# A change to a kernel

A Trainium2 kernel in raw Bass. Each change is traced through the code before it is run; then its result is given, and at the end why.

## The inputs

From the reference program:

~~~python
D_MODEL = 1024
BATCH = 1
SEQ = 256
DEPTH = 2
N_BRANCH = 4
ROPE_THETA = 500000.0
NORM_EPS = 1e-6
NEG_INF = -1e30
QBLOCK = 128
MAX_POS_OFFSET = 1024
A_GROUPS = 4
A_GROUP_DIM = 64
A_WIDTH = A_GROUPS * A_GROUP_DIM
A_CHUNK = 128
B_HEADS = 4
B_HEAD_DIM = 64
B_WIDTH = B_HEADS * B_HEAD_DIM
B_ROT_DIM = B_HEAD_DIM // 4
MOBA_BLOCK = 256
MOBA_TOPK = 3
MOBA_QCHUNK = 64
C_HEADS = 4
C_Q_RANK = 192
C_KV_RANK = 128
C_NOPE_DIM = 64
C_ROPE_DIM = 32
C_V_DIM = 64
C_QK_DIM = C_NOPE_DIM + C_ROPE_DIM
C_WIDTH = C_HEADS * C_V_DIM
D_WIDTH = 256
D_CONV = 31
FFN_DIM = 2816
N_EXPERTS = 8
TOP_K = 2
EXPERT_DIM = 1408
EXPERT_ROWS = 512
N_DENSE = (DEPTH + 1) // 2
N_MOE = DEPTH // 2
GATE_COLS = N_BRANCH * D_MODEL
A_COLS = 2 * A_WIDTH
B_COLS = 3 * B_WIDTH
C_COLS = C_Q_RANK + C_KV_RANK + C_ROPE_DIM
D_COLS = 2 * D_WIDTH
IN_COLS = GATE_COLS + A_COLS + B_COLS + C_COLS + D_COLS
kernel_name = 'hybrid_gated_gmlp_moba_mla_conv_moe_trunk'
~~~

The reference program's inputs, by name, type and shape:

~~~text
x: float32 [1, 256, 1024]
positions: int32 [1, 256]
attn_norm: float32 [2, 1024]
ffn_norm: float32 [2, 1024]
w_in: float32 [2, 1024, 6240]
a_ln_g: float32 [2, 256]
a_ln_b: float32 [2, 256]
a_ws: float32 [2, 4, 128, 128]
a_bs: float32 [2, 4, 128]
b_qn: float32 [2, 64]
b_kn: float32 [2, 64]
c_cq_norm: float32 [2, 192]
c_ckv_norm: float32 [2, 128]
c_w_uq: float32 [2, 192, 384]
c_w_ukv: float32 [2, 128, 512]
c_qn: float32 [2, 96]
c_kn: float32 [2, 96]
d_conv_w: float32 [2, 31, 256]
d_conv_b: float32 [2, 256]
d_ln_g: float32 [2, 256]
d_ln_b: float32 [2, 256]
w_branch: float32 [2, 4, 256, 1024]
w_out: float32 [2, 1024, 1024]
ffn_w_gate: float32 [1, 1024, 2816]
ffn_w_up: float32 [1, 1024, 2816]
ffn_w_down: float32 [1, 2816, 1024]
moe_router: float32 [1, 1024, 8]
moe_router_b: float32 [1, 8]
moe_w_gate: float32 [1, 8, 1024, 1408]
moe_w_up: float32 [1, 8, 1024, 1408]
moe_w_down: float32 [1, 8, 1408, 1024]
~~~

## The kernel

This version passes the check below. Parts that the changes do not touch are left out, as marked.

~~~python
from contextlib import ExitStack
import numpy as np
import concourse.bass as bass
from concourse import mybir
F32 = mybir.dt.float32
F32R = mybir.dt.float32r
I32 = mybir.dt.int32
U32 = mybir.dt.uint32
ALU = mybir.AluOpType
ACT = mybir.ActivationFunctionType
AX_X = mybir.AxisListType.X
P = 128
D = 1024
T = 256
MT = T // P
KD = D // P
DEPTH = 2
NB = 4
BW = 256
HEADS = 4
HD = 64
B_ROT = 16
CQ, CKV, CR = 192, 128, 32
C_QK = HD + CR
D_CONV = 31
FFN = 2816
NE = 8
EDIM = 1408
GATES = NB * D
# ... lines 30 to 39 left out
PIECE = 2048
HALF = PIECE // 2
RING = 3
ERING = 6
CHUNK_ORDER = [2, 3, 1, 4, 0]
WIDTHS = [min(512, REST - 512 * c) for c in range(5)]
MIX_PIECES = 33
FSTEP = 256
FSTEPS = FFN // FSTEP
FFN_BASE = MIX_PIECES
MOE_BASE = 2 * MIX_PIECES + 3 * FSTEPS
ESTEPS = [256] * 5 + [128]
PASS_PIECES = 18
SLOTS = 128
PASSES = 12
ORDER = [("g", 0), ("u", 0)]
# ... lines 56 to 61 stand in the diff
          'moe_w_gate', 'moe_w_up', 'moe_w_down']
N_PARAM = 17
def build_trunk(nc, a, out):
    with ExitStack() as ctx:
        base = (nc.sbuf_base + 63) // 64 * 64
        top = [base]
        def place(name, shape, dt=F32):
            n = 4 * int(np.prod(shape[1:]))
            t = nc.alloc_sbuf_tensor_at(name, shape, dt, offset=top[0])
            top[0] += (n + 31) // 32 * 32
            return t
        x = place("x", [P, MT, D])
        h = place("h", [P, MT * D])
        hTh = place("hTh", [P, KD, T], F32R)
        hTl = place("hTl", [P, KD, T], F32R)
# ... lines 77 to 79 left out
        gain = place("gain", [P, D])
        ident = place("ident", [P, P])
# ... lines 82 to 86 left out
        eps = place("eps", [P, 1])
        wr = place("wr", [P, KD, NE])
        rbias = place("rbias", [P, NE])
        wrh = place("wrh", [P, KD, NE], F32R)
        wrl = place("wrl", [P, KD, NE], F32R)
# ... lines 92 to 100 left out
        ssum = place("ssum", [P, MT])
        rstd = place("rstd", [P, 2, MT])
        stat = place("stat", [P, 64])
        shared = top[0]
        gates = place("gates", [P, MT, GATES])
# ... lines 106 to 109 left out
        oTh = place("oTh", [P, NB, 2, T], F32R)
        oTl = place("oTl", [P, NB, 2, T], F32R)
# ... lines 112 to 127 left out
        end = top[0]
        top[0] = shared
        sig = place("sig", [P, MT, FSTEP])
        act = place("act", [P, MT, FSTEP])
        aTh = [place(f"aTh{i}", [P, 2, T], F32R) for i in range(2)]
        aTl = [place(f"aTl{i}", [P, 2, T], F32R) for i in range(2)]
        ering = ring + [place(f"ring{i}", [P, PIECE]) for i in range(RING, ERING)]
        htokh = place("htokh", [P, MT, D], F32R)
        htokl = place("htokl", [P, MT, D], F32R)
        xgh = place("xgh", [P, KD, P], F32R)
        xgl = place("xgl", [P, KD, P], F32R)
# ... lines 139 to 142 left out
        pickT = place("pickT", [P, T], F32R)
# ... lines 144 to 149 stand in the diff
        wtop = place("wtop", [P, MT, 2])
# ... lines 151 to 158 left out
        eprod = place("eprod", [P, 3, NE])
        eidf = place("eidf", [P, PASSES])
# ... lines 161 to 167 stand in the diff
        probs = h[:, 0:HEADS * 384].rearrange("p (h k) -> p h k", h=HEADS)
# ... lines 169 to 172 left out
        bank = [ctx.enter_context(nc.psum_tensor(f"bank{i}", [P, 512], F32)) for i in range(8)]
        def sem(name):
            return ctx.enter_context(nc.semaphore(name))
        x_in = [sem(f"x_in{m}") for m in range(MT)]
        pos_in, iota_ready = sem("pos_in"), sem("iota_ready")
        out_done = sem("out_done")
        raw_in = [sem(f"raw_in{i}") for i in range(ERING)]
        hi_done, lo_done, w_used = sem("hi_done"), sem("lo_done"), sem("w_used")
        const_ready = sem("const_ready")
        pool_seq, dve_seq, act_seq = sem("pool_seq"), sem("dve_seq"), sem("act_seq")
        gain_in, gain_free = sem("gain_in"), sem("gain_free")
# ... lines 184 to 190 stand in the diff
        ang_ready, trig_ready = sem("ang_ready"), sem("trig_ready")
# ... lines 192 to 210 left out
        br_ev = sem("br_ev")
        zpad_ready = sem("zpad_ready")
        m0_done = sem("m0_done")
        yT_mm, yT_hi, yT_lo = sem("yT_mm"), sem("yT_hi"), sem("yT_lo")
        sig_ready, act_ready = sem("sig_ready"), sem("act_ready")
# ... lines 216 to 223 stand in the diff
        wslot_ready, diff_ready = sem("wslot_ready"), sem("diff_ready")
# ... lines 225 to 229 left out
        class Piece:
            def __init__(self, first, i=0, per_round=0, experts=False):
                self.number = first + per_round * i
                self.first = first
                if experts:
# ... lines 235 to 241 stand in the diff
                    self.slot = first % RING
                    self.landed = 16 * (per_round // RING) * i + 16 * (first // RING + 1)
                    self.raw = ring[self.slot]
                    self.depth = RING
            def part(self, hf):
                return (2 * self.first + hf) % 4
        def split_hi(eng, pc, n=HALF):
            eng.wait_ge(raw_in[pc.slot], pc.landed)
            for hf in range(2):
                if pc.first >= 2:
                    eng.wait_ge(w_used, 2 * pc.number + hf - 3)
                nc.scalar.copy(whi[pc.part(hf)][:, 0:n], pc.raw[:, hf * n:(hf + 1) * n]).then_inc(hi_done, 1)
        def split_lo(eng, pc, n=HALF):
            for hf in range(2):
                eng.wait_ge(hi_done, 2 * pc.number + hf + 1)
                q = pc.part(hf)
                nc.vector.tensor_tensor(wlo[q][:, 0:n], pc.raw[:, hf * n:(hf + 1) * n],
                                        whi[q][:, 0:n].bitcast(F32), ALU.subtract).then_inc(lo_done, 1)
        def w_half(eng, pc, hf, n, cols):
            eng.wait_ge(lo_done, 2 * pc.number + hf + 1)
            q = pc.part(hf)
            return (whi[q][:, 0:n].rearrange("p (k c) -> p k c", c=cols),
                    wlo[q][:, 0:n].rearrange("p (k c) -> p k c", c=cols))
        def mm3(o, sh, sl, wh, wl, start, stop):
            nc.tensor.matmul(o, sh, wh, start=start, stop=False)
            nc.tensor.matmul(o, sh, wl, start=False, stop=False)
            return nc.tensor.matmul(o, sl, wh, start=False, stop=stop)
        def mixer_pieces(l):
            b = (MIX_PIECES + 3 * FSTEPS) * l
            return [Piece(b + i) for i in range(MIX_PIECES)]
        def after_mixer(l, j):
            return Piece(FFN_BASE + j) if l == 0 else Piece(MOE_BASE + j, 0, PASS_PIECES, experts=True)
# ... lines 274 to 286 left out
        n_chunk = 13
        block = ctx.enter_context(nc.Block())
        @block.sync
        def _(sp):
            for m in range(MT):
                sp.dma_start(x[:, m, :], a['x'][0, P * m:P * (m + 1), :]).then_inc(x_in[m], 16)
# ... lines 293 to 300 stand in the diff
                for ci in range(n_chunk):
                    c0, n = chunk_cols(ci)
                    slots = chunk_pieces(ci)
                    kk = KD // len(slots)
# ... lines 305 to 311 stand in the diff
# ... lines 312 to 331 left out
            def expert_stream(p, e):
                sp.wait_ge(lo_done, 2 * MOE_BASE)
                for j, (kind, s) in enumerate(ORDER):
                    n = ESTEPS[s]
                    pc = Piece(MOE_BASE + j, p, PASS_PIECES, experts=True)
                    if j == RING:
                        sp.wait_ge(layer_done, 2)
# ... lines 339 to 344 stand in the diff
            with sp.Fori(0, NE - 1) as p:
                expert_stream(p, p)
            sp.wait_ge(tab_ready, 1)
# ... lines 348 to 417 left out
# ... lines 418 to 427 stand in the diff
                pe.wait_ge(param_in, 16 * N_PARAM * (l + 1))
                pe.wait_ge(hT_lo, 8 * l + 4)
# ... lines 430 to 539 left out
            def d_mean(l, src, ready, done, b):
                pe.wait_ge(ready, l + 1)
                for c in range(2):
# ... lines 543 to 559 stand in the diff
                        last.then_inc(m0_done, 1)
            def mixer(l):
# ... lines 562 to 579 left out
                def small(s):
# ... lines 581 to 606 left out
                    if s == 23:
# ... lines 608 to 638 stand in the diff
                        for m in range(MT):
                            t = slice(P * m, P * (m + 1))
                            for c in range(2):
                                last = mm3(bank[2 * m + c][:, :], hTh[:, k, t], hTl[:, k, t],
# ... lines 643 to 652 stand in the diff
                        for m in range(tiles):
                            t = slice(P * m, P * (m + 1))
                            last = mm3(out_bank(m)[:, col:col + n], st_h[:, k, t], st_l[:, k, t], wh[:, j, :],
# ... lines 656 to 667 stand in the diff
# ... lines 668 to 691 left out
                with pe.Fori(0, 3) as it:
                    for r in range(2):
                        body(2 * it + 3 + r, (3 + r) % 2, FFN_BASE + 8 + 3 * r, it, 6)
# ... lines 695 to 711 stand in the diff
# ... lines 712 to 714 left out
                nc.tensor.matmul(bank[6][:, 16:24], ones[:, :], mem[1], start=False, stop=True).then_inc(rank_mm, 1)
# ... lines 716 to 741 left out
            def expert_pass(p, before=None):
                first = before is None
                pe.wait_ge(gat_lo, 2 * p + 2)
                def down(s, pc):
# ... lines 746 to 749 left out
                    for hf in range(2):
                        wh, wl = w_half(pe, pc, hf, nk * D // 2, 512)
                        for c in range(nk):
                            k, cc = (hf, c) if nk == 2 else (0, hf)
# ... lines 754 to 759 stand in the diff
                        last = nc.tensor.transpose(bank[4][:, P * k:P * (k + 1)], act[:, 0, P * k:P * (k + 1)],
                                                   ident[:, :])
                    last.then_inc(e_aT_mm, 1)
                for j, (kind, s) in enumerate(ORDER):
# ... lines 764 to 766 left out
                    if kind == "d":
# ... lines 768 to 770 left out
# ... lines 771 to 777 stand in the diff
# ... lines 778 to 798 left out
        def _(act_e):
            own = [0]
            def link(ins):
# ... lines 802 to 825 stand in the diff
# ... lines 826 to 838 left out
            def gate_sigmoid(l, n):
                act_e.wait_ge(prj_ev, n_chunk * l + 5 + 2 * (n + 1))
                for m in range(MT):
                    g = gates[:, m, D * n:D * (n + 1)]
                    nc.scalar.activation(g, g, ACT.Sigmoid).then_inc(gate_sig, 1)
            def mixer(l):
                pcs = mixer_pieces(l)
                last_of = {chunk_pieces(ci)[-1]: ci for ci in range(n_chunk)}
# ... lines 847 to 861 stand in the diff
                        act_e.wait_ge(cms, l + 1)
                        nc.scalar.activation(stat[:, 16:18], stat[:, 16:18], ACT.Sqrt, bias=eps[:, 0:1], scale=1.0 / CQ)
                        nc.scalar.activation(stat[:, 18:20], stat[:, 18:20], ACT.Sqrt, bias=eps[:, 0:1],
                                             scale=1.0 / CKV).then_inc(cms_root, 1)
# ... lines 866 to 917 left out
                    if s == 24:
                        act_e.wait_ge(dvar_mm, l + 1)
                        nc.scalar.activation(dsd, bank[5][:, 0:T], ACT.Sqrt, bias=eps[:, 0:1]).then_inc(dms_root, 1)
                        act_e.wait_ge(dlin_ready, l + 1)
                        nc.scalar.activation(zpad[:, :, 0:T], dxc[:, :, :], ACT.Sigmoid).then_inc(dsig_ready, 1)
                        gate_sigmoid(l, 2)
                    if s == 25:
# ... lines 925 to 942 stand in the diff
                                   bank[6 + par][:, :].rearrange("p (k t) -> p k t", t=T)).then_inc(aT_hi, 1)
                def body(i, par, first, it, per, ahead=True):
# ... lines 945 to 948 left out
# ... lines 949 to 954 stand in the diff
                with act_e.Fori(0, 4) as it:
                    for r in range(2):
# ... lines 957 to 963 stand in the diff
# ... lines 964 to 998 left out
            def rows_upper(q):
                act_e.wait_ge(w_used, 2 * (MOE_BASE + PASS_PIECES) + 2 * PASS_PIECES * q)
                act_e.wait_ge(wslot_ready, q + 1)
                for c in range(2):
# ... lines 1003 to 1024 stand in the diff
            expert_pass(0)
            act_e.wait_ge(tab_ready, 1)
# ... lines 1027 to 1031 left out
        def _(dve):
            own = [0]
            def link(ins):
                own[0] += 1
# ... lines 1036 to 1061 stand in the diff
                c2 = float(np.float32(np.round((two_pi - c1) * 2 ** 21) / 2 ** 21))
# ... lines 1063 to 1251 left out
            def d_finish(l):
# ... lines 1253 to 1259 left out
                dve.wait_ge(dsig_ready, l + 1)
# ... lines 1261 to 1300 stand in the diff
# ... lines 1301 to 1343 left out
                    if s == 26:
# ... lines 1345 to 1367 stand in the diff
                                    aTh[par][:, :, :].bitcast(F32), ALU.subtract).then_inc(aT_lo, 1)
                def body(i, par, first, it, per, ahead=True):
# ... lines 1370 to 1372 left out
# ... lines 1373 to 1378 stand in the diff
# ... lines 1379 to 1381 left out
                body(9, 1, FFN_BASE + 26, 0, 0)
# ... lines 1383 to 1390 stand in the diff
                V.memset(tab[:, :, :], 0.0)
# ... lines 1392 to 1404 stand in the diff
# ... lines 1405 to 1412 left out
                for s in range(2):
                    for m in range(MT):
# ... lines 1415 to 1420 stand in the diff
# ... lines 1421 to 1505 left out
            def rows_lower(q):
                for c in range(2):
                    dve.wait_ge(y_hi, 2 * q + c + 1)
                    o = slice(512 * c, 512 * (c + 1))
                    V.scalar_tensor_tensor(out=yl[:, o], in0=bank[c][:, :], scalar=wslot[:, 0:1],
                                           in1=yh[:, o].bitcast(F32), op0=ALU.mult, op1=ALU.subtract).then_inc(y_lo, 1)
            def scattered(q, m):
                for c in range(2):
# ... lines 1514 to 1533 stand in the diff
            expert_pass(0)
            dve.wait_ge(tab_ready, 1)
# ... lines 1536 to 1554 left out
~~~

## The check

Each version is built for the chip and then run in the instruction-level simulator with its race detector on. The run must end, and the outputs must be finite and agree with the reference within bounds. A version can fail by a data race, a semaphore race, a deadlock, NaN or inf, wrong values, a read of memory that it has not written, or a refusal by the build. The simulator fills memory that was never written with NaN and refuses most reads of bytes that still belong to an earlier tile. The race detector takes semaphore waits and drains, with what follows from them, as order. Queue order serves between TensorE's matmuls and transposes, except in the row-tile case below; on another engine it does not order a compute instruction's write after an earlier compute instruction's read, whatever the distance. It also counts as data races, when nothing orders them, two engines on one PSUM bank and 32-partition quadrant, reads included; two matmuls from different row tiles of one tiling mode into one bank and quadrant; and two Pool instructions in which different Q7 cores both read or both write the same 16 partitions, the cores being counted from each operand's start partition. A wait on an engine's compute instruction covers its earlier compute instructions. Most reads of SBUF or PSUM bytes last written under another tensor's name are refused, padding included.

## Change 1, to the kernel above

~~~diff
--- before.py
+++ after.py
@@ -56,6 +56,7 @@
 for _s in range(1, 6):
     ORDER += [("g", _s), ("u", _s), ("d", _s - 1)]
 ORDER += [("d", 5)]
+PAIRED = [j for j, (_k, _s) in enumerate(ORDER) if _s == 5 and _k != "d"]
 INPUTS = ['x', 'positions', 'attn_norm', 'ffn_norm', 'w_in', 'a_ln_g', 'a_ln_b', 'a_ws', 'a_bs', 'b_qn', 'b_kn',
           'c_cq_norm', 'c_ckv_norm', 'c_w_uq', 'c_w_ukv', 'c_qn', 'c_kn', 'd_conv_w', 'd_conv_b', 'd_ln_g',
           'd_ln_b', 'w_branch', 'w_out', 'ffn_w_gate', 'ffn_w_up', 'ffn_w_down', 'moe_router', 'moe_router_b',
@@ -144,6 +145,7 @@
         wcol = place("wcol", [P, MT])
         wslot = place("wslot", [P, 1])
         lg = place("lg", [P, MT, NE])
+        lgT = place("lgT", [P, T])
         top8 = place("top8", [P, MT, 8])
         idx8 = place("idx8", [P, MT, 8], U32)
         idxf = place("idxf", [P, MT, 2])
@@ -161,7 +163,9 @@
         eidi = place("eidi", [P, PASSES], I32)
         lastf = place("lastf", [P, 1])
         lasti = place("lasti", [P, 1], I32)
+        squares = place("squares", [P, MT, D])
         top[0] = max(end, top[0])
+        print("mixer end", end, "moe end", top[0], "base", shared)
         assert top[0] <= nc.sbuf_usable_end, (top[0], nc.sbuf_usable_end)
         hm = h[:, :].rearrange("p (m d) -> p m d", m=MT)
         scr0, scr1 = h[:, 0:D], h[:, D:2 * D]
@@ -184,7 +188,7 @@
         param_in = sem("param_in")
         layer_done = sem("layer_done")
         x_new = sem("x_new")
-        rms_sum, rms_root, h_ready = sem("rms_sum"), sem("rms_root"), sem("h_ready")
+        rms_root, rstd_ready, h_ready = sem("rms_root"), sem("rstd_ready"), sem("h_ready")
         hT_mm, hT_hi, hT_lo = sem("hT_mm"), sem("hT_hi"), sem("hT_lo")
         prj_ev = sem("prj_ev")
         wprep_mm, wprep_ev = sem("wprep_mm"), sem("wprep_ev")
@@ -216,8 +220,8 @@
         aT_mm, aT_hi, aT_lo = sem("aT_mm"), sem("aT_hi"), sem("aT_lo")
         router_in, tok_hi, tok_lo, wr_hi, wr_lo = (sem("router_in"), sem("tok_hi"), sem("tok_lo"), sem("wr_hi"),
                                                    sem("wr_lo"))
-        lg_mm, top_ready, wtop_ready, member_ready, rank_mm, tab_ready = (
-            sem("lg_mm"), sem("top_ready"), sem("wtop_ready"), sem("member_ready"), sem("rank_mm"),
+        lg_mm, lgT_ev, lgT_mm, wtop_ready, member_ready, rank_mm, tab_ready = (
+            sem("lg_mm"), sem("lgT_ev"), sem("lgT_mm"), sem("wtop_ready"), sem("member_ready"), sem("rank_mm"),
             sem("tab_ready"))
         e_sig, e_act = sem("e_sig"), sem("e_act")
         silu_ready, e_silu = sem("silu_ready"), sem("e_silu")
@@ -235,7 +239,10 @@
                     j = first - MOE_BASE
                     self.slot = j % ERING
                     before = MOE_BASE // RING if self.slot < RING else 0
-                    self.landed = 16 * (per_round // ERING) * i + 16 * (before + j // ERING + 1)
+                    paired = [q for q in PAIRED if q % ERING == self.slot]
+                    extra = 1 if paired and j >= paired[0] else 0
+                    self.landed = (16 * (PASS_PIECES // ERING + len(paired)) * i
+                                   + 16 * (before + j // ERING + 1 + extra))
                     self.raw = ering[self.slot]
                     self.depth = ERING
                 else:
@@ -293,8 +300,10 @@
             def fetch(pc, src, k, cols):
                 if pc.first >= pc.depth:
                     sp.wait_ge(lo_done, 2 * pc.number - 2 * pc.depth + 2)
-                sp.dma_start(pc.raw[:, 0:k * cols].rearrange("p (k c) -> p k c", c=cols),
-                             src).then_inc(raw_in[pc.slot], 16)
+                dst = pc.raw[:, 0:k * cols].rearrange("p (k c) -> p k c", c=cols)
+                if len(src.shape) == 4:
+                    dst = pc.raw[:, 0:k * cols].rearrange("p (h k c) -> p h k c", h=2, c=cols)
+                sp.dma_start(dst, src).then_inc(raw_in[pc.slot], 16)
             def mixer_stream(l):
                 pcs = mixer_pieces(l)
                 w = a['w_in'][l].rearrange("(k p) n -> p k n", p=P)
@@ -305,7 +314,7 @@
                     for j, s in enumerate(slots):
                         fetch(pcs[s], w[:, kk * j:kk * (j + 1), c0:c0 + n], kk, n)
                 for n in range(NB):
-                    fetch(pcs[25 + n], a['w_branch'][l, n].rearrange("(k p) n -> p k n", p=P), 2, D)
+                    fetch(pcs[25 + n], a['w_branch'][l, n].rearrange("(k p) (c n) -> p c k n", p=P, n=512), 4, 512)
                 wo = a['w_out'][l].rearrange("(k p) n -> p k n", p=P)
                 for j in range(4):
                     fetch(pcs[29 + j], wo[:, 2 * j:2 * j + 2, :], 2, D)
@@ -339,6 +348,13 @@
                     if kind == "d":
                         src = ed[bass.ds(e, 1), :, 2 * s:2 * s + n // P, :].rearrange("e p k n -> (e p) k n")
                         fetch(pc, src, n // P, D)
+                    elif s == 5:
+                        sp.wait_ge(lo_done, 2 * pc.number - 2 * pc.depth + 2)
+                        k0 = 0 if kind == "g" else KD // 2
+                        for i, w in enumerate((eg, eu)):
+                            src = w[bass.ds(e, 1), :, k0:k0 + KD // 2, 256 * s:256 * s + n]
+                            sp.dma_start(pc.raw[:, 0:KD * n].rearrange("p (k c) -> p k c", c=2 * n)[:, :, n * i:n * i + n],
+                                         src.rearrange("e p k n -> (e p) k n")).then_inc(raw_in[pc.slot], 16)
                     else:
                         w = eg if kind == "g" else eu
                         fetch(pc, w[bass.ds(e, 1), :, :, 256 * s:256 * s + n].rearrange("e p k n -> (e p) k n"), KD, n)
@@ -418,10 +434,10 @@
         def _(pe):
             def transposed_h(k):
                 for m in range(MT):
-                    pe.wait_ge(h_ready, 2 * k + m + 1)
                     for g in range(2):
+                        pe.wait_ge(h_ready, 4 * k + 2 * m + g + 1)
                         for j in range(4):
-                            last = nc.tensor.transpose(bank[4 + 2 * m + g][:, P * j:P * (j + 1)],
+                            last = nc.tensor.transpose(bank[4 + m + 2 * g][:, P * j:P * (j + 1)],
                                                        hm[:, m, P * (4 * g + j):P * (4 * g + j + 1)], ident[:, :])
                         last.then_inc(hT_mm, 1)
             def prep(l):
@@ -543,17 +559,15 @@
                     last = nc.tensor.matmul(bank[b][:, 0:T], mean_w[:, :], src[:, c, :], start=(c == 0),
                                             stop=(c == 1))
                 last.then_inc(done, 1)
-            def tile_by_tile(pc, b0, tokens, start, bank_read=None):
+            def tile_by_tile(pc, tokens):
                 w = [w_half(pe, pc, hf, HALF, D) for hf in range(2)]
                 for m in range(MT):
                     for c in range(2):
-                        if bank_read is not None:
-                            bank_read(m, c)
                         for hf in range(2):
                             sh, sl = tokens(m, hf)
                             o = slice(512 * c, 512 * (c + 1))
-                            last = mm3(bank[b0 + 2 * m + c][:, :], sh, sl, w[hf][0][:, 0, o], w[hf][1][:, 0, o],
-                                       start and hf == 0, hf == 1)
+                            last = mm3(bank[2 * m + c][:, :], sh, sl, w[hf][0][:, 0, o], w[hf][1][:, 0, o], False,
+                                       hf == 1)
                             if m == 1 and c == 1:
                                 last.then_inc(w_used, 1)
                     if m == 0:
@@ -608,31 +622,40 @@
                         d_mean(l, dacc, conv_ready, dmean_mm, 7)
                     if s == 24:
                         d_mean(l, zpad[:, :, 0:T], dsq_ready, dvar_mm, 5)
-                pe.wait_ge(hT_lo, 8 * l + 4)
                 for ci in range(n_chunk):
                     for s in chunk_pieces(ci):
+                        if s < 2:
+                            pe.wait_ge(hT_lo, 8 * l + 2 * s + 2)
                         proj_piece(ci, s)
                         small(s)
                 for n in range(NB):
-                    pc = pcs[25 + n]
                     pe.wait_ge(o_lo[n], l + 1)
+                    if n == 0:
+                        pe.wait_ge(prj_ev, n_chunk * (l + 1))
                     if n == 1:
                         pe.wait_ge(dms_root, l + 1)
-                    if n == 0:
-                        pe.wait_ge(prj_ev, n_chunk * (l + 1))
-                    tile_by_tile(pc, 4 * (n % 2), lambda m, hf: (oTh[:, n, hf, P * m:P * (m + 1)],
-                                                                 oTl[:, n, hf, P * m:P * (m + 1)]), True,
-                                 (lambda m, c: pe.wait_ge(br_ev, 4 * (NB * l + n - 2) + 2 * m + c + 1))
-                                 if n >= 2 else None)
-                for m in range(MT):
-                    for g in range(2):
-                        pe.wait_ge(br_ev, 4 * (NB * l + 3) + 2 * m + g + 1)
+                    for c in range(2):
+                        if n >= 2:
+                            pe.wait_ge(br_ev, 4 * (NB * l + n - 2) + 2 * c + 2)
+                        wh, wl = w_half(pe, pcs[25 + n], c, HALF, 512)
+                        for m in range(MT):
+                            t = slice(P * m, P * (m + 1))
+                            for k in range(2):
+                                last = mm3(bank[4 * (n % 2) + 2 * c + m][:, :], oTh[:, n, k, t], oTl[:, n, k, t],
+                                           wh[:, k, :], wl[:, k, :], k == 0, k == 1)
+                        last.then_inc(w_used, 1)
+                def merged_T(g):
+                    for m in range(MT):
+                        pe.wait_ge(br_ev, 4 * (NB * l + 3) + 2 * g + m + 1)
                         for j in range(4):
-                            last = nc.tensor.transpose(bank[4 + 2 * m + g][:, P * j:P * (j + 1)],
+                            last = nc.tensor.transpose(bank[4 + 2 * g + m][:, P * j:P * (j + 1)],
                                                        hm[:, m, P * (4 * g + j):P * (4 * g + j + 1)], ident[:, :])
                         last.then_inc(yT_mm, 1)
-                pe.wait_ge(yT_lo, 4 * (l + 1))
+                merged_T(0)
+                pe.wait_ge(yT_lo, 4 * l + 2)
                 for j in range(3):
+                    if j == 2:
+                        pe.wait_ge(yT_lo, 4 * l + 4)
                     for hf in range(2):
                         wh, wl = w_half(pe, pcs[29 + j], hf, HALF, D)
                         k = 2 * j + hf
@@ -643,10 +666,14 @@
                                            wh[:, 0, 512 * c:512 * (c + 1)], wl[:, 0, 512 * c:512 * (c + 1)],
                                            k == 0, k == KD - 1)
                         last.then_inc(w_used, 1)
-                tile_by_tile(pcs[32], 0, lambda m, hf: (hTh[:, 6 + hf, P * m:P * (m + 1)],
-                                                        hTl[:, 6 + hf, P * m:P * (m + 1)]), False)
-            def gate_up(pc, col, n, out_bank, st_h, st_l, tiles):
+                    if j == 0:
+                        merged_T(1)
+                tile_by_tile(pcs[32], lambda m, hf: (hTh[:, 6 + hf, P * m:P * (m + 1)],
+                                                     hTl[:, 6 + hf, P * m:P * (m + 1)]))
+            def gate_up(pc, col, n, out_bank, st_h, st_l, tiles, first=False):
                 for hf in range(2):
+                    if first:
+                        pe.wait_ge(hT_lo, 4 + 2 * hf + 2)
                     wh, wl = w_half(pe, pc, hf, 4 * n, n)
                     for j in range(4):
                         k = 4 * hf + j
@@ -656,12 +683,11 @@
                                        wl[:, j, :], k == 0, k == KD - 1)
                     last.then_inc(w_used, 1)
             def ffn():
-                pe.wait_ge(hT_lo, 8)
                 gu = lambda m: bank[4 + m]
                 def step_gu(i, pg, pu, first=False):
                     if not first:
                         pe.wait_ge(act_ready, i)
-                    gate_up(pg, 0, FSTEP, gu, hTh, hTl, MT)
+                    gate_up(pg, 0, FSTEP, gu, hTh, hTl, MT, first)
                     gate_up(pu, FSTEP, FSTEP, gu, hTh, hTl, MT)
                 def step_T(i, par):
                     pe.wait_ge(act_ready, i + 1)
@@ -695,17 +721,22 @@
                 for i in (9, 10):
                     body(i, i % 2, FFN_BASE + 2 + 3 * (i - 1), 0, 0)
                 pe.wait_ge(aT_lo, 11)
-                tile_by_tile(Piece(FFN_BASE + 32), 0, lambda m, hf: (aTh[0][:, hf, P * m:P * (m + 1)],
-                                                                     aTl[0][:, hf, P * m:P * (m + 1)]), False)
+                tile_by_tile(Piece(FFN_BASE + 32), lambda m, hf: (aTh[0][:, hf, P * m:P * (m + 1)],
+                                                                  aTl[0][:, hf, P * m:P * (m + 1)]))
             def router():
                 pe.wait_ge(hT_lo, 16)
                 pe.wait_ge(wr_lo, 1)
-                for m in range(MT):
-                    t = slice(P * m, P * (m + 1))
-                    for k in range(KD):
-                        last = mm3(bank[7][:, 8 * m:8 * m + 8], hTh[:, k, t], hTl[:, k, t], wrh[:, k, :], wrl[:, k, :],
-                                   k == 0, k == KD - 1)
+                o = bank[7][0:NE, 0:T]
+                for k in range(KD):
+                    nc.tensor.matmul(o, wrh[:, k, :], hTh[:, k, :], start=(k == 0), stop=False)
+                    nc.tensor.matmul(o, wrh[:, k, :], hTl[:, k, :], start=False, stop=False)
+                    last = nc.tensor.matmul(o, wrl[:, k, :], hTh[:, k, :], start=False, stop=(k == KD - 1))
                 last.then_inc(lg_mm, 1)
+                pe.wait_ge(lgT_ev, 1)
+                for m in range(MT):
+                    last = nc.tensor.transpose(bank[6][:, 32 + 8 * m:40 + 8 * m], lgT[0:NE, P * m:P * (m + 1)],
+                                               ident[0:NE, 0:NE])
+                last.then_inc(lgT_mm, 1)
                 pe.wait_ge(member_ready, 1)
                 mem = [tab[:, 2 + m, 0:NE] for m in range(MT)]
                 nc.tensor.matmul(bank[6][:, 0:8], upstrict[:, :], mem[0], start=True, stop=True)
@@ -754,6 +785,14 @@
                             last = mm3(bank[cc][:, :], aTh[s % 2][:, k, 0:P], aTl[s % 2][:, k, 0:P], wh[:, c, :],
                                        wl[:, c, :], s == 0 and k == 0, s == 5)
                         last.then_inc(w_used, 1)
+                def paired_gate_up(pc, k0, n, out_bank):
+                    for hf in range(2):
+                        wh, wl = w_half(pe, pc, hf, 4 * n, 2 * n)
+                        for j in range(2):
+                            k = k0 + 2 * hf + j
+                            last = mm3(out_bank[:, 0:2 * n], xgh[:, k, :], xgl[:, k, :], wh[:, j, :], wl[:, j, :],
+                                       k == 0, k == KD - 1)
+                        last.then_inc(w_used, 1)
                 def turn(s):
                     pe.wait_ge(e_act, 6 * p + s + 1)
                     for k in range(ESTEPS[s] // P):
@@ -771,7 +810,10 @@
                         if s == 4:
                             gather(p + 1, (1,))
                         continue
-                    gate_up(pc, 0 if kind == "g" else n, n, gu, xgh, xgl, 1)
+                    if s == 5:
+                        paired_gate_up(pc, 0 if kind == "g" else KD // 2, n, gu(0))
+                    else:
+                        gate_up(pc, 0 if kind == "g" else n, n, gu, xgh, xgl, 1)
                     if kind == "u" and s == 0:
                         if not first:
                             scatter(before)
@@ -802,24 +844,33 @@
                 own[0] += 1
                 ins.then_inc(act_seq, 1)
                 act_e.wait_ge(act_seq, own[0])
-            def token_norm(k):
-                nc.scalar.activation(stat[:, 62:63], eps[:, 0:1], ACT.Sqrt)
-                for m in range(MT):
-                    if k == 0:
-                        act_e.wait_ge(x_in[m], 16)
-                    else:
-                        act_e.wait_ge(x_new, 4 * (k - 1) + 2 * m + 2)
-                    link(nc.scalar.activation(hm[:, m, :], x[:, m, :], ACT.Square, accum_out=ssum[:, m:m + 1]))
-                    nc.scalar.activation(rstd[:, 0, m:m + 1], ssum[:, m:m + 1], ACT.Sqrt, bias=eps[:, 0:1],
-                                         scale=1.0 / D).then_inc(rms_root, 1)
-                if k:
-                    norm_upper(k)
-            def norm_upper(k):
-                for m in range(MT):
-                    for g in range(2):
-                        act_e.wait_ge(hT_mm, 4 * k + 2 * m + g + 1)
-                        nc.scalar.copy(hTh[:, 4 * g:4 * g + 4, P * m:P * (m + 1)],
-                                       bank[4 + 2 * m + g][:, :].rearrange("p (k t) -> p k t", t=P)).then_inc(hT_hi, 1)
+            def square_sum(k, m):
+                idle = gates[:, 1, (2 + m) * D:(3 + m) * D] if k < 3 else squares[:, m, :]
+                return nc.scalar.activation(idle, x[:, m, :], ACT.Square, accum_out=ssum[:, m:m + 1])
+            def norm_upper(k, m):
+                for g in range(2):
+                    act_e.wait_ge(hT_mm, 4 * k + 2 * m + g + 1)
+                    nc.scalar.copy(hTh[:, 4 * g:4 * g + 4, P * m:P * (m + 1)],
+                                   bank[4 + m + 2 * g][:, :].rearrange("p (k t) -> p k t", t=P)).then_inc(hT_hi, 1)
+            def token_norm(k, piece=None):
+                if k == 0:
+                    norm_upper(k, 0)
+                    norm_upper(k, 1)
+                    split_hi(act_e, Piece(0))
+                    split_hi(act_e, Piece(1))
+                    link(square_sum(k, 0))
+                else:
+                    act_e.wait_ge(x_new, 4 * (k - 1) + 2)
+                    square_sum(k, 0)
+                    norm_upper(k, 0)
+                    norm_upper(k, 1)
+                if 0 < k < 3:
+                    split_hi(act_e, piece)
+                link(square_sum(k, 1))
+                nc.scalar.activation(rstd[:, 0, :], ssum[:, :], ACT.Sqrt, bias=eps[:, 0:1],
+                                     scale=1.0 / D).then_inc(rms_root, 1)
+                if k == 3:
+                    split_hi(act_e, piece)
             def attention_exp(l, which):
                 act_e.wait_ge(mx_ready, 2 * l + which + 1)
                 for m in range(MT):
@@ -847,15 +898,24 @@
                 def chunk_ev(ci):
                     c0, n = chunk_cols(ci)
                     act_e.wait_ge(w_used, 2 * pcs[chunk_pieces(ci)[-1]].number + 2)
+                    if ci == 0:
+                        act_e.wait_ge(rstd_ready, 2 * l + 1)
                     for m in range(MT):
                         dst = prj[:, m, c0 - GATES:c0 - GATES + n] if ci < 5 else gates[:, m, c0:c0 + n]
-                        last = nc.scalar.copy(dst, bank[2 * (ci % 2) + m][:, 0:n])
+                        last = nc.scalar.mul(dst, bank[2 * (ci % 2) + m][:, 0:n], rstd[:, 1, m:m + 1])
                     last.then_inc(prj_ev, 1)
+                def merged_upper(g):
+                    for m in range(MT):
+                        act_e.wait_ge(yT_mm, 4 * l + 2 * g + m + 1)
+                        nc.scalar.copy(hTh[:, 4 * g:4 * g + 4, P * m:P * (m + 1)],
+                                       bank[4 + 2 * g + m][:, :].rearrange("p (k t) -> p k t", t=P)).then_inc(yT_hi, 1)
                 for s in range(MIX_PIECES):
+                    if s == 28:
+                        merged_upper(0)
                     if s + 2 < MIX_PIECES:
                         split_hi(act_e, pcs[s + 2], piece_half(s + 2))
-                    else:
-                        split_hi(act_e, after_mixer(l, s + 2 - MIX_PIECES))
+                    elif s + 2 == MIX_PIECES:
+                        split_hi(act_e, after_mixer(l, 0))
                     if s in last_of:
                         chunk_ev(last_of[s])
                     if s == 3:
@@ -925,18 +985,14 @@
                         act_e.wait_ge(do_ready, l + 1)
                         nc.scalar.copy(oTh[:, 3, :, :], dacc[:, :, :]).then_inc(o_hi[3], 1)
                         gate_sigmoid(l, 3)
-                    if s == 28:
-                        for m in range(MT):
-                            for g in range(2):
-                                act_e.wait_ge(yT_mm, 4 * l + 2 * m + g + 1)
-                                nc.scalar.copy(hTh[:, 4 * g:4 * g + 4, P * m:P * (m + 1)],
-                                               bank[4 + 2 * m + g][:, :].rearrange("p (k t) -> p k t", t=P)
-                                               ).then_inc(yT_hi, 1)
+                    if s == 29:
+                        merged_upper(1)
             def ffn():
                 def sigmoid(i, pu):
                     act_e.wait_ge(w_used, 2 * pu.number + 2)
                     for m in range(MT):
-                        nc.scalar.activation(sig[:, m, :], bank[4 + m][:, 0:FSTEP], ACT.Sigmoid).then_inc(sig_ready, 1)
+                        nc.scalar.activation(sig[:, m, :], bank[4 + m][:, 0:FSTEP], ACT.Sigmoid,
+                                             scale=rstd[:, 1, m:m + 1]).then_inc(sig_ready, 1)
                 def turned(i, par):
                     act_e.wait_ge(aT_mm, i + 1)
                     nc.scalar.copy(aTh[par][:, :, :],
@@ -949,6 +1005,7 @@
                     if ahead:
                         split_hi(act_e, Piece(first + 3, it, per))
                     turned(i, par)
+                act_e.wait_ge(rstd_ready, 2)
                 sigmoid(0, Piece(FFN_BASE + 1))
                 split_hi(act_e, Piece(FFN_BASE + 2))
                 turned(0, 0)
@@ -957,7 +1014,7 @@
                         body(2 * it + 1 + r, (1 + r) % 2, FFN_BASE + 2 + 3 * r, it, 6)
                 body(9, 1, FFN_BASE + 26, 0, 0)
                 body(10, 0, FFN_BASE + 29, 0, 0, ahead=False)
-                for j in range(3):
+                for j in range(2):
                     split_hi(act_e, Piece(FFN_BASE + 32 + j))
             def expert_pass(p, before=None):
                 first = before is None
@@ -1003,22 +1060,22 @@
                     nc.scalar.mul(yh[:, 512 * c:512 * (c + 1)], bank[c][:, :], wslot[:, 0:1]).then_inc(y_hi, 1)
             act_e.wait_ge(const_ready, 1)
             token_norm(0)
-            split_hi(act_e, Piece(0))
-            split_hi(act_e, Piece(1))
-            norm_upper(0)
             act_e.wait_ge(ang_ready, 2)
             nc.scalar.activation(sinT[:, :, :], sinT[:, :, :], ACT.Sin)
             nc.scalar.activation(cosT[:, :, :], cosT[:, :, :], ACT.Sin).then_inc(trig_ready, 1)
             mixer(0)
-            token_norm(1)
+            token_norm(1, after_mixer(0, 1))
             act_e.wait_ge(router_in, 32)
             nc.scalar.copy(wrh[:, :, :], wr[:, :, :]).then_inc(wr_hi, 1)
             ffn()
-            token_norm(2)
+            token_norm(2, Piece(FFN_BASE + 34))
             mixer(1)
-            token_norm(3)
+            token_norm(3, after_mixer(1, 1))
+            act_e.wait_ge(lg_mm, 1)
+            nc.scalar.copy(lgT[0:NE, :], bank[7][0:NE, 0:T]).then_inc(lgT_ev, 1)
+            act_e.wait_ge(rstd_ready, 4)
             for m in range(MT):
-                nc.scalar.copy(htokh[:, m, :], hm[:, m, :]).then_inc(tok_hi, 1)
+                nc.scalar.mul(htokh[:, m, :], hm[:, m, :], rstd[:, 1, m:m + 1]).then_inc(tok_hi, 1)
             act_e.wait_ge(diff_ready, 1)
             nc.scalar.activation(wtop[:, :, :], diff[:, :, :], ACT.Sigmoid).then_inc(wtop_ready, 1)
             gathered_upper(0)
@@ -1036,26 +1093,41 @@
                 ins.then_inc(dve_seq, 1)
                 dve.wait_ge(dve_seq, own[0])
             V = nc.vector
-            def lower_hT(k, done, hi, first):
-                for m in range(MT):
-                    for g in range(2):
-                        dve.wait_ge(hi, first + 2 * m + g + 1)
+            def lower_hT(done, hi, count, halves=(0, 1)):
+                for g in halves:
+                    for m in range(MT):
+                        dve.wait_ge(hi, count(m, g))
                         o = slice(P * m, P * (m + 1))
                         V.tensor_tensor(hTl[:, 4 * g:4 * g + 4, o],
-                                        bank[4 + 2 * m + g][:, :].rearrange("p (k t) -> p k t", t=P),
+                                        bank[4 + m + 2 * g][:, :].rearrange("p (k t) -> p k t", t=P),
                                         hTh[:, 4 * g:4 * g + 4, o].bitcast(F32), ALU.subtract).then_inc(done, 1)
-            def token_norm(k):
+            def token_norm(k, last_piece=None, stage=0, piece=None):
                 dve.wait_ge(gain_in, 16 * (k + 1))
                 for m in range(MT):
-                    dve.wait_ge(rms_root, 2 * k + m + 1)
-                    link(V.reciprocal(rstd[:, 1, m:m + 1], rstd[:, 0, m:m + 1]))
-                    V.scalar_tensor_tensor(out=hm[:, m, :], in0=x[:, m, :], scalar=rstd[:, 1, m:m + 1], in1=gain[:, :],
-                                           op0=ALU.mult, op1=ALU.mult).then_inc(h_ready, 1)
+                    if k == 0:
+                        dve.wait_ge(x_in[m], 16)
+                    elif m == 0:
+                        dve.wait_ge(m0_done, stage)
+                    else:
+                        dve.wait_ge(w_used, 2 * last_piece.number + 2)
+                    for c in range(2):
+                        cols = slice(512 * c, 512 * (c + 1))
+                        o = x[:, m, cols]
+                        if k:
+                            V.tensor_tensor(o, o, bank[2 * m + c][:, :], ALU.add).then_inc(x_new, 1)
+                            dve.wait_ge(x_new, 4 * (k - 1) + 2 * m + c + 1)
+                        V.tensor_tensor(hm[:, m, cols], o, gain[:, cols], ALU.mult).then_inc(h_ready, 1)
                 V.engine_nop().then_inc(gain_free, 2)
-                if k:
-                    norm_lower(k)
-            def norm_lower(k):
-                lower_hT(k, hT_lo, hT_hi, 4 * k)
+                lower_hT(hT_lo, hT_hi, lambda m, g: 4 * k + 2 * m + g + 1)
+                if k == 0:
+                    split_lo(dve, Piece(0))
+                    split_lo(dve, Piece(1))
+                elif k < 3:
+                    split_lo(dve, piece)
+                dve.wait_ge(rms_root, k + 1)
+                V.reciprocal(rstd[:, 1, :], rstd[:, 0, :]).then_inc(rstd_ready, 1)
+                if k == 3:
+                    split_lo(dve, piece)
             def angles():
                 two_pi = 2 * np.pi
                 c1 = 6.28125
@@ -1261,40 +1333,29 @@
                 V.tensor_tensor(dacc[:, :, :], dxc[:, :, :], zpad[:, :, 0:T], ALU.mult).then_inc(do_ready, 1)
             def merge(l, n, pc):
                 dve.wait_ge(gate_sig, 2 * (NB * l + n + 1))
-                for m in range(MT):
-                    if m == 0:
-                        dve.wait_ge(m0_done, 6 * l + n + 1)
-                    else:
-                        dve.wait_ge(w_used, 2 * pc.number + 2)
-                    for c in range(2):
+                for c in range(2):
+                    dve.wait_ge(w_used, 2 * pc.number + c + 1)
+                    for m in range(MT):
                         g = gates[:, m, D * n + 512 * c:D * n + 512 * (c + 1)]
                         y = hm[:, m, 512 * c:512 * (c + 1)]
-                        b = bank[4 * (n % 2) + 2 * m + c][:, :]
+                        b = bank[4 * (n % 2) + 2 * c + m][:, :]
                         if n == 0:
                             V.tensor_tensor(y, g, b, ALU.mult).then_inc(br_ev, 1)
                         else:
                             link(V.tensor_tensor(g, g, b, ALU.mult))
                             V.tensor_tensor(y, y, g, ALU.add).then_inc(br_ev, 1)
-            def add_to_x(pc, stage):
-                for m in range(MT):
-                    if m == 0:
-                        dve.wait_ge(m0_done, stage)
-                    else:
-                        dve.wait_ge(w_used, 2 * pc.number + 2)
-                    for c in range(2):
-                        o = x[:, m, 512 * c:512 * (c + 1)]
-                        V.tensor_tensor(o, o, bank[2 * m + c][:, :], ALU.add).then_inc(x_new, 1)
             def mixer(l):
                 pcs = mixer_pieces(l)
                 taps = {13: (0, 6), 14: (6, 4), 15: (10, 4), 16: (14, 6), 17: (20, 6), 18: (26, 8), 19: (34, 8),
                         20: (42, 8), 21: (50, 8), 22: (58, 4)}
                 for s in range(MIX_PIECES):
-                    if s == MIX_PIECES - 1:
-                        add_to_x(pcs[s], 6 * l + 5)
+                    if s == 28:
+                        merge(l, 3, pcs[s])
+                        lower_hT(yT_lo, yT_hi, lambda m, g: 4 * l + 2 * g + m + 1, (0,))
                     if s + 2 < MIX_PIECES:
                         split_lo(dve, pcs[s + 2], piece_half(s + 2))
-                    else:
-                        split_lo(dve, after_mixer(l, s + 2 - MIX_PIECES))
+                    elif s + 2 == MIX_PIECES:
+                        split_lo(dve, after_mixer(l, 0))
                     if s == 2:
                         prep(l)
                     if s == 3:
@@ -1345,23 +1406,33 @@
                         dve.wait_ge(o_hi[3], l + 1)
                         V.tensor_tensor(oTl[:, 3, :, :], dacc[:, :, :], oTh[:, 3, :, :].bitcast(F32),
                                         ALU.subtract).then_inc(o_lo[3], 1)
-                    if 25 <= s < 29:
+                    if 25 <= s < 28:
                         merge(l, s - 25, pcs[s])
-                    if s == 28:
-                        lower_hT(l, yT_lo, yT_hi, 4 * l)
+                    if s == 29:
+                        lower_hT(yT_lo, yT_hi, lambda m, g: 4 * l + 2 * g + m + 1, (1,))
                 V.engine_nop().then_inc(layer_done, 1)
-            def swiglu(m, b, n, e_done, e_count, out_sem):
+            def swiglu(m, b, n, e_done, e_count, out_sem, scaled=False):
                 s = sig[:, m, 0:n]
-                V.tensor_tensor(s, s, b[:, 0:n], ALU.mult).then_inc(e_done, 1)
+                r = rstd[:, 1, m:m + 1]
+                if scaled:
+                    V.scalar_tensor_tensor(out=s, in0=b[:, 0:n], scalar=r, in1=s, op0=ALU.mult,
+                                           op1=ALU.mult).then_inc(e_done, 1)
+                else:
+                    V.tensor_tensor(s, s, b[:, 0:n], ALU.mult).then_inc(e_done, 1)
                 dve.wait_ge(e_done, e_count)
-                ins = V.tensor_tensor(act[:, m, 0:n], s, b[:, n:2 * n], ALU.mult)
+                if scaled:
+                    ins = V.scalar_tensor_tensor(out=act[:, m, 0:n], in0=b[:, n:2 * n], scalar=r, in1=s, op0=ALU.mult,
+                                                 op1=ALU.mult)
+                else:
+                    ins = V.tensor_tensor(act[:, m, 0:n], s, b[:, n:2 * n], ALU.mult)
                 if out_sem is not None:
                     ins.then_inc(out_sem, 1)
             def ffn():
                 def gated(i):
                     for m in range(MT):
                         dve.wait_ge(sig_ready, 2 * i + m + 1)
-                        swiglu(m, bank[4 + m], FSTEP, silu_ready, 2 * i + m + 1, act_ready if m else None)
+                        swiglu(m, bank[4 + m], FSTEP, silu_ready, 2 * i + m + 1,
+                               act_ready if m else None, scaled=True)
                 def turned(i, par):
                     dve.wait_ge(aT_hi, i + 1)
                     V.tensor_tensor(aTl[par][:, :, :], bank[6 + par][:, :].rearrange("p (k t) -> p k t", t=T),
@@ -1373,6 +1444,7 @@
                     if ahead:
                         split_lo(dve, Piece(first + 3, it, per))
                     turned(i, par)
+                dve.wait_ge(rstd_ready, 2)
                 gated(0)
                 split_lo(dve, Piece(FFN_BASE + 2))
                 turned(0, 0)
@@ -1383,8 +1455,6 @@
                 body(10, 0, FFN_BASE + 29, 0, 0, ahead=False)
                 split_lo(dve, Piece(FFN_BASE + 32))
                 split_lo(dve, Piece(FFN_BASE + 33))
-                add_to_x(Piece(FFN_BASE + 32), 6)
-                split_lo(dve, Piece(FFN_BASE + 34))
             def router_prep():
                 dve.wait_ge(iota_ready, 1)
                 V.tensor_copy(iotaf[:, :], iotai[:, :])
@@ -1392,13 +1462,12 @@
                 dve.wait_ge(wr_hi, 1)
                 V.tensor_tensor(wrl[:, :, :], wr[:, :, :], wrh[:, :, :].bitcast(F32), ALU.subtract).then_inc(wr_lo, 1)
             def router():
-                for m in range(MT):
-                    dve.wait_ge(tok_hi, m + 1)
-                    V.tensor_tensor(htokl[:, m, :], hm[:, m, :], htokh[:, m, :].bitcast(F32),
-                                    ALU.subtract).then_inc(tok_lo, 1)
-                dve.wait_ge(lg_mm, 1)
-                link(V.tensor_tensor(lg[:, :, :], bank[7][:, 0:16].rearrange("p (m e) -> p m e", m=MT),
-                                     rbias[:, :].unsqueeze(1).to_broadcast([P, MT, NE]), ALU.add))
+                dve.wait_ge(lgT_mm, 1)
+                dve.wait_ge(rstd_ready, 4)
+                for m in range(MT):
+                    last = V.scalar_tensor_tensor(out=lg[:, m, :], in0=bank[6][:, 32 + 8 * m:40 + 8 * m],
+                                                  scalar=rstd[:, 1, m:m + 1], in1=rbias[:, :], op0=ALU.mult, op1=ALU.add)
+                link(last)
                 for m in range(MT):
                     last = V.max(top8[:, m, :], lg[:, m, :])
                 link(last)
@@ -1415,6 +1484,11 @@
                         last = V.tensor_scalar(hot[:, s, m, :], iotaf[:, 0:NE], idxf[:, m, s:s + 1], None, ALU.is_equal)
                 link(last)
                 V.tensor_tensor(tab[:, 2:4, 0:NE], hot[:, 0, :, :], hot[:, 1, :, :], ALU.add).then_inc(member_ready, 1)
+                for m in range(MT):
+                    dve.wait_ge(tok_hi, m + 1)
+                    V.scalar_tensor_tensor(out=htokl[:, m, :], in0=hm[:, m, :], scalar=rstd[:, 1, m:m + 1],
+                                           in1=htokh[:, m, :].bitcast(F32), op0=ALU.mult,
+                                           op1=ALU.subtract).then_inc(tok_lo, 1)
                 dve.wait_ge(member_ready, 1)
                 dve.wait_ge(wtop_ready, 1)
                 for m in range(MT):
@@ -1514,20 +1588,17 @@
                     dve.wait_ge(sca_mm, 4 * q + 2 * m + c + 1)
                     o = x[:, m, 512 * c:512 * (c + 1)]
                     V.tensor_tensor(o, o, bank[(0, 5)[m] + c][:, :], ALU.add).then_inc(sca_add, 1)
+            token_norm(0)
             dve.wait_ge(const_ready, 1)
             dve.wait_ge(pos_in, 16)
             angles()
-            token_norm(0)
-            split_lo(dve, Piece(0))
-            split_lo(dve, Piece(1))
-            norm_lower(0)
             mixer(0)
-            token_norm(1)
+            token_norm(1, Piece(MIX_PIECES - 1), 1, after_mixer(0, 1))
             router_prep()
             ffn()
-            token_norm(2)
+            token_norm(2, Piece(FFN_BASE + 32), 2, Piece(FFN_BASE + 34))
             mixer(1)
-            token_norm(3)
+            token_norm(3, mixer_pieces(1)[-1], 3, after_mixer(1, 1))
             router()
             pick_slots(0)
             gathered_lower(0)
~~~

### Trace

**Step 1, hunks in order.**
- `PAIRED`: ORDER indices of g5 and u5.
- `lgT` [P,T] and `squares` [P,2,1024] join the second overlay.
- `rms_sum` and `top_ready` go; `rstd_ready`, `lgT_ev`, `lgT_mm` come.
- `Piece.landed` counts an extra DMA.
- `fetch` accepts 4-D sources; `w_branch` is stored half by half; step 5 of each expert is stored as paired gate/up columns.
- PE: `transposed_h` on bank 4+m+2g, `tile_by_tile` cut to the last pieces, branches by column half, `merged_T`, `gate_up` with `first`, transposed router, `paired_gate_up`.
- ACT: `square_sum`, new `token_norm`, scaled `chunk_ev`, `merged_upper`, scaled sigmoid, `lgT` copy, scaled `htokh`.
- DVE: `lower_hT`, fused `token_norm`, `merge` by column half, `add_to_x` gone, `swiglu` scaled, router on bank 6, `htokl` later, `token_norm(0)` before `angles`.

**Step 2, algebra.** `hm` is now x·gain, without rstd. Does every consumer restore it? `chunk_ev` multiplies by `rstd[:, 1, m:m + 1]`. FFN: the sigmoid has `scale=rstd`; DVE forms (gate·r)·sig, then (up·r)·s. Router: `op0=ALU.mult, op1=ALU.add` with `rbias`. `htokh` and `htokl` multiply by rstd, so expert `swiglu` rightly stays unscaled. All printed consumers are restored.

**Step 3, token_norm(0).** DVE waits `x_in[m]` and `gain_in`, then increments `h_ready` to 1..4. PE waits 4k+2m+g+1 = 1,2,3,4 and fills banks 4,6,5,7. ACT copies the same banks; `hT_hi` reaches 4. DVE goes g outer, m inner, waiting for counts 1,3,2,4, so `hT_lo` 2 means k 0..3 for both token tiles. PE waits `8 * l + 2 * s + 2`: 2 for piece 0, 4 for piece 1. Both match. ACT and DVE never read one bank together, since DVE waits for ACT's copy. ACT never waits on x directly, but `hT_mm` leads to `h_ready` and to `x_in`. ACT splits 0 and 1 before the square sums, and DVE lowers them before its `rms_root` wait: no cycle.

**Step 4, later norms.** `tile_by_tile` is called three times, once per mixer end and once per FFN end, giving `m0_done` 1,2,3; stages 1,2,3 agree. At k=1 m=0, DVE adds banks 0 and 1 while PE fills 2 and 3; m=1 waits `w_used` 2·32+2 = 66. `x_new` runs 1..4, and ACT waits 4·0+2 = 2. Does `square_sum(1, 1)` see tile 1? `norm_upper(1, 1)` waits `hT_mm` 8, which follows `h_ready` 8 and so `x_new` 4. Does rewriting `hTh` race with PE's last m=1 matmuls? The transposes follow them on PE, and matmuls complete in program order as the Trainium skill's TensorE page says, so `hT_mm` covers them.

**Step 5, rstd and ssum.** `rstd_ready` is 1,2,3,4; mixers wait 1 and 3, FFN 2, router 4. A rewrite of `rstd[:, 1]` follows `rms_root` from ACT, whose earlier scale reads it covers. DVE's own `swiglu` reads are covered through `x_new`, then ACT. `ssum` at k+1 is written after `x_new`, which follows DVE's previous `rms_root` wait. Closed.

**Step 6, square scratch.** `gates[:, 1, 2D:4D]` is bytes 24K to 32K of the overlay. At k=1 the gates were last touched by DVE merges before `x_new`, so ACT's wait orders them. FFN uses `sig`, `act`, `aTh`, `aTl`: bytes 0 to 12K, clear of it. At k=3 expert DMAs may fill ering 3..5 at 12K to 36K; there `squares`, a separate tensor, is used instead. That choice closes the clash.

**Step 7, early layer_done.** The nop no longer follows the add to x. By then DVE has finished merge 3, the last reader of gates, and PE's remaining reads are `hTh`, `hTl` and the split buffers, outside the overlay. Other waiters on `layer_done` are left out.

**Step 8, branches.** The source [P,c,k,512] lands as h,k,c: 2·2·512 = 2048. `w_half(..., c, HALF, 512)` yields two k rows of half c. Bank is 4(n%2)+2c+m, and `merge` uses the same. For n=2, c=0, PE waits `br_ev` 16l+2, the first two merges of n=0; c=1 waits 16l+4. `merged_T(g)` waits 4(4l+3)+2g+m+1, the merge that read that very bank. `yT_lo` 4l+2 guards k 0..3, and 4l+4 comes before k=4.

Is there a cycle? ACT at s=28 waits for `merged_T(0)`, which needs merge 3, which needs piece 28, already split at s=26. `split_hi(31)` waits `w_used` 59 and 60, from piece 29, whose stationary data need only half 0. PE then issues `merged_T(1)`, and ACT serves it after that split. No cycle.

**Step 9, splits at stage borders.** Piece 34 waits `w_used` 65 and 66, from piece 32. ACT's FFN tail splits 65 and 66, then token_norm(2) splits 67; DVE does the same. Expert piece 99 is split at s=31 and 100 in token_norm(3). Each is split once.

**Step 10, paired experts.** PAIRED = [14, 15], slots 2 and 3. Slot 2 holds j=2,8,14, with four DMAs per pass: waits before+1, +2, +4, then +64 in value per pass. The wait covers both DMAs in full. The two destinations are disjoint: k=4 rows of 256, columns 0:128 and 128:256. PE reads 512 elements as two rows of 256; k runs 0..3 from slot 14 and 4..7 from slot 15, start at 0, stop at 7. Output columns 0:256 keep the old layout. The expert sigmoid's wait is left out; in the passing code gate and up already shared that bank, so a read before the up piece would have collided.

**Step 11, router.** Stationary `wrh[:, k, :]` is 128×8 and moving is 128×256, so the output [8,256] fits bank 7, free after `hT_lo` 16. ACT writes `lgT[0:NE, :]` after `lg_mm`; PE transposes those same rows into bank 6 columns 32..47 after `lgT_ev`; DVE reads after `lgT_mm`, with one PSUM input. Rank matmuls into bank 6 wait for `member_ready`, issued after DVE's read. `tok_hi` needs only `rstd_ready` 4 on ACT, so moving `htokl` later creates no cycle.

**Step 12, what cannot be seen.** The overlay grows by about 9 KiB, but its total cannot be formed. Any leftover use of `rms_sum` or `top_ready`, and other waiters on changed counts, would stand in unprinted lines. Whether the builder accepts the 4-D copy the Trainium skill does not say; both sides carry the same four sizes.

**Step 13, weighing.** No printed place fails. The riskiest new access is the square written over `gates` while merges use it, closed by `act_e.wait_ge(x_new, 4 * (k - 1) + 2)`. The forecast is a pass, with space and the 4-D copy as the leftover risk.

Verdict before the run: it passes the check (chance of passing: 76 in 100).

### Result

The version passed the check.

## Why change 1 passed

A near version failed with a data race:

~~~text
RaceCondition: Single-core race (core 0)
READ(rstd_86) without proper synchronization with prior op WRITE(rstd_86) which is DVE instruction #715, but this READ is only synchronized with DVE instructions through #714.
Prior Instruction I-7862 : DVE Reciprocal wait:S[rms_root]>=4 out=[dt.float32@rstd_86_set+2:[[4, 128], [1, 2]]] in=[dt.float32@rstd_86_set:[[4, 128], [1, 2]]]  update:S[rstd_ready]++1
[cut]
~~~

From that version to this one:

~~~diff
--- before.py
+++ after.py
@@ -1445,4 +1445,5 @@
                         split_lo(dve, Piece(first + 3, it, per))
                     turned(i, par)
+                dve.wait_ge(rstd_ready, 2)
                 gated(0)
                 split_lo(dve, Piece(FFN_BASE + 2))
@@ -1463,4 +1464,5 @@
             def router():
                 dve.wait_ge(lgT_mm, 1)
+                dve.wait_ge(rstd_ready, 4)
                 for m in range(MT):
                     last = V.scalar_tensor_tensor(out=lg[:, m, :], in0=bank[6][:, 32 + 8 * m:40 + 8 * m],
~~~

The easiest place to break is DVE reading its own new result. In `token_norm(3)`, `V.reciprocal(rstd[:, 1, :], rstd[:, 0, :])` writes rstd. `router` then uses `rstd[:, 1, m:m + 1]` as a scalar operand on the same engine.

`dve.wait_ge(lgT_mm, 1)` does not order that pair. Its chain runs back through `lgT_ev` and `lg_mm` to `pe.wait_ge(hT_lo, 16)`, whose increments come from `lower_hT`, before the reciprocal. ACT takes `act_e.wait_ge(rstd_ready, 4)` only after the `lgT` copy. `dve.wait_ge(rstd_ready, 4)` closes the gap.

The near version lacks that line. Its message names the Reciprocal with `rms_root]>=4`, hence the fourth norm, as #715, and a read synchronized only through #714. That fits a chain ending at the last `lower_hT`. The reader is cut off, and is likely the router's `scalar_tensor_tensor`.

The FFN wait looks redundant: `sig_ready` already follows ACT's wait for `rstd_ready` 2.

The deciding rule is the check's: queue order is not enough on DVE. The VectorE page agrees that same-engine read-after-write needs a wait, but measured that one intervening DVE op removes the staleness. Here `split_lo` intervenes, so chip harm in the near version is unclear (not run).

The trace in hindsight. No step truly decided it. Step 5 came closest: it counted "FFN 2, router 4" for `rstd_ready`, but never asked whether DVE's read of its own reciprocal needs that wait, and step 13 named the `gates` scratch as the riskiest access instead.

Step 10: "from slot 14 and 4..7 from slot 15" is false. 14 and 15 are ORDER indices; the slots are 2 and 3.

Step 11: "`tok_hi` needs only `rstd_ready` 4 on ACT" is false. ACT also passes `act_e.wait_ge(lg_mm, 1)` first; there is still no cycle.

The pass settles step 12's doubts for the build and simulator: space, the 4-D copy and leftover uses of removed semaphores. Steps 7, 10 and 12 partly rested on unprinted lines.

To carry over. When a change makes an engine consume a scalar that it computed itself, follow each wait before the read back to its increments, and check that one of them is made by the producing instruction or a later compute instruction on its engine, or that an explicit drain of the engine stands between the write and the read; a long chain through other engines may start just before it.
